# A change to a kernel

A Trainium2 kernel in raw Bass. Each change is traced through the code before it is run; then its result is given, and at the end why.

## The inputs

From the reference program:

~~~python
D_MODEL = 1024
BATCH = 1
SEQ = 256
DEPTH = 2
HEAD_DIM = 64
ATTN_Q_HEADS = 8
ATTN_KV_HEADS = 2
ATTN_GROUP = ATTN_Q_HEADS // ATTN_KV_HEADS
ATTN_WIDTH = ATTN_Q_HEADS * HEAD_DIM
ATTN_KV_WIDTH = ATTN_KV_HEADS * HEAD_DIM
WINDOW = 128
ATTN_BLOCK = 128
RWKV_HEADS = 8
RWKV_WIDTH = RWKV_HEADS * HEAD_DIM
DECAY_LORA = 64
ICLR_LORA = 64
GATE_LORA = 128
RWKV_SIZES = (RWKV_WIDTH, RWKV_WIDTH, RWKV_WIDTH, DECAY_LORA, ICLR_LORA, GATE_LORA)
RWKV_COLS = sum(RWKV_SIZES)
RWKV_LN_EPS = 64e-5
RET_HEADS = 8
RET_WIDTH = RET_HEADS * HEAD_DIM
RET_CHUNK = 128
ROPE_BASE = 10000.0
N_BRANCH = 3
IN_SIZES = (ATTN_WIDTH, ATTN_KV_WIDTH, ATTN_KV_WIDTH, RWKV_COLS,
            RET_WIDTH, RET_WIDTH, RET_WIDTH, RET_WIDTH, N_BRANCH * D_MODEL)
IN_WIDTH = sum(IN_SIZES)
D_FF = -((-8 * D_MODEL) // (3 * 256)) * 256
NORM_EPS = 1e-6
DEPTH_2 = 1
MIX_WIDTH = D_MODEL
MLSTM_WIDTH = MIX_WIDTH // 2
MLSTM_HEADS = 4
MLSTM_HEAD_DIM = MLSTM_WIDTH // MLSTM_HEADS
MLSTM_CHUNK = 128
def setup_inputs(seed=0):
    out = dict(first_inputs(seed))
    for name, value in second_inputs(seed + 1).items():
        if name != "x":
            out[name + "_2"] = value
    return out
def setup_inputs(seed=0):
    import zlib
    import numpy as np
    out = dict(_drawn_inputs(seed))
    spreads = {}
    factors = {'attn_q_norm_g': 8.0,
     'attn_k_norm_g': 8.0,
     'attn_sinks': 29.424,
     'rwkv_w2': 8.0,
     'rwkv_k_k': 7.343,
     'rwkv_k_a': 4.51,
     'rwkv_lnx_g': 4.644,
     'rwkv_lnx_b': 4.991,
     'b_ada_2': 2.696,
     'g_mix_2': 5.49,
     'conv_qk_b_2': 34.292,
     'mlstm_norm_g_2': 8.0,
     'conv_hy_b_2': 3.012,
     'hy_freq_2': 5.851,
     'hyena_norm_g_2': 8.0,
     'g_ffn_2': 5.645,
     'g_final_2': 8.007}
    for name, (base, spread) in spreads.items():
        noise = np.random.default_rng([zlib.crc32(name.encode()), seed]).standard_normal(out[name].shape)
        drawn = base * np.exp(spread * noise) if base else spread * noise
        out[name] = jnp.asarray(drawn.astype(out[name].dtype))
    for name, factor in factors.items():
        out[name] = (out[name] * factor).astype(out[name].dtype)
    return out
~~~

## The kernel

This version passes the check below. Parts that the changes do not touch are left out, as marked.

~~~python
import math
from contextlib import ExitStack
import numpy as np
import concourse.bass as bass
import concourse.mybir as mybir
from concourse.alu_op_type import AluOpType as ALU
F32 = mybir.dt.float32
U32 = mybir.dt.uint32
F32R = mybir.dt.float32r
ACT = mybir.ActivationFunctionType
AX = mybir.AxisListType.X
P = 128
# ... lines 13 to 17 left out
HD = 64
HEADS = 8
# ... lines 20 to 29 left out
B_AK, B_AV, B_R, B_K, B_V, B_LORA, B_GD, B_AQ, B_RQ, B_RK, B_RV, B_RG, B_GATE = (
# ... lines 31 to 67 left out
BLOCK = 1 << BASE_LEVEL
# ... lines 69 to 74 left out
def part_count(l, n, half=1):
    before = sum(2 if m in TILED else 1 for m in SPLIT if m < n)
    return FIRST_PARTS - 1 + PARTS * l + before + (half + 1 if n in TILED else 1)
def low_count(l, n, half=1):
    return part_count(l, n, half) + (half if (l, n) == (0, 1) else l > 0 or n > 1)
# ... lines 80 to 100 left out
def layer_constants():
# ... lines 102 to 106 left out
    half = HD // 2
    same = p // HD == f // HD
    c[:, C_PERM:C_PERM + P] = np.where(same & (p == f + half), -1.0, 0) + np.where(same & (p == f - half), 1.0, 0)
    for kv in range(2):
        c[:, C_DUP + kv * P:C_DUP + (kv + 1) * P] = p == kv * HD + f % HD
    inv = (1.0 / (np.float32(10000.0) ** (np.arange(half, dtype=np.float32) * np.float32(2.0) / HD))).astype(np.float32)
    ang = np.arange(T, dtype=np.float32)[None, :] * inv[:, None]
    c[:, C_COS:C_COS + T] = np.tile(np.cos(ang), (P // half, 1))
    c[:, C_SIN:C_SIN + T] = np.tile(np.sin(ang), (P // half, 1))
# ... lines 116 to 176 left out
def build(nc, io):
    ctx = ExitStack()
    with ctx:
# ... lines 180 to 204 left out
        PS = ctx.enter_context(nc.psum_tensor("PS", [P, 8, 512], F32))
# ... lines 206 to 240 left out
        GT, Y = w_(7168, HB, T), w_(8192, HB, T)
# ... lines 242 to 313 left out
        def bank(l, q):
# ... lines 315 to 358 left out
        HSE, HE, HTE, YE = flat(32), flat(34), flat(36), flat(38)
# ... lines 360 to 368 left out
        E2F = w_(0, 4, T)
# ... lines 370 to 388 left out
        names2 = """two_loaded f_hid f_arg f_sin f_abs f_win f_h f_filt f_sum kf_ready kf_out
            sq2 ss2 std2 h2_ready act2 dve2 conv_ready conv_act gate_rows ln_rows rows_ready em_rows
            m_tr m_out m_s m_em m_emo m_arg m_exp m_w m_num m_h
            z_tr z_out u2_ready yf_ready yt_ready z_ready2 r_sq r_ss r_std r_rs r_wide cat_ready
# ... lines 393 to 396 left out
        S = {n: again[i - 1] if 0 < i <= len(again) else sem(n) for i, n in enumerate(names2)}
        (two_loaded, f_hid, f_arg, f_sin, f_abs, f_win, f_h, f_filt, f_sum, kf_ready, kf_out,
         sq2, ss2, std2, h2_ready, act2, dve2, conv_ready, conv_act, gate_rows, ln_rows, rows_ready, em_rows,
         m_tr, m_out, m_s, m_em, m_emo, m_arg, m_exp, m_w, m_num, m_h,
         z_tr, z_out, u2_ready, yf_ready, yt_ready, z_ready2, r_sq, r_ss, r_std, r_rs, r_wide, cat_ready,
# ... lines 402 to 414 left out
        def second_sync(sp, load, by_rows):
            for n in range(TWO_SLOTS):
# ... lines 417 to 420 left out
                else:
                    sp.wait_ge(block_done, BASE2 + 12 + 2 * ((n - 8) // 2))
                s = n % RING
                if n < 8:
                    at, cols = IN2_ORDER[n]
                    by_rows(io["w_in_2"][0][:, at:at + cols], s, cols)
                else:
                    s, half = out_place(n - 8), n % 2
                    by_rows(io["w_out_2"][0][:, 256 * (n - 8):256 * (n - 7)], s, 256, ring[:, s, 2048 * half:2048 * (half + 1)])
            def expert_load(e, n, m):
                if n < 8:
                    w = io[("w_gate_2", "w_up_2")[n // 4]][0][e]
                    rows = 2
                    w = w[rows * P * (n % 4):rows * P * (n % 4 + 1), :]
                else:
                    rows = 4
                    w = io["w_down_2"][0][e][rows * P * (n - 8):rows * P * (n - 7), :]
                sp.dma_start(expert_slot(m), w.rearrange("(p r) n -> p (r n)", r=rows)).then_inc(place_full(m), 16)
            def expert_half(e, dh, m):
                for d in (2, 3):
                    w = io["w_down_2"][0][e][4 * P * d:4 * P * (d + 1), 512 * dh:512 * (dh + 1)]
                    sp.dma_start(expert_slot(m)[:, 2048 * (d - 2):2048 * (d - 1)].rearrange("p (r n) -> p r n", n=512),
                                 w.rearrange("(p r) n -> p r n", r=4)).then_inc(place_full(m), 16)
            for m in range(PAIR * EXPERT_SLOTS):
                if m == 1:
                    sp.wait_ge(block_done, BASE2 + 16)
                elif m == 2:
                    sp.wait_ge(yt_ready, 4)
                elif m == 5:
                    sp.wait_ge(r_ss, 2)
                elif m == 6:
                    sp.wait_ge(block_done, BASE2 + 18)
                elif m == 7:
                    sp.wait_ge(block_done, BASE2 + 20)
                elif m > 2 * RING_E:
                    sp.wait_ge(expert_slots, EXPERT_SLOTS + m - RING_E + 1)
                    sp.sem_inc(slot_freed, 1)
                elif m > EXTRA:
                    sp.wait_ge(expert_slots, EXPERT_SLOTS + m - RING_E)
                    sp.sem_inc(slot_freed, 1)
                if m == EXTRA:
                    w = io["w_down_2"][0][0][0:4 * P, :].rearrange("(p h r) n -> h p (r n)", h=2, r=2)
                    sp.dma_start(extra[0], w[0]).then_inc(con_loaded, 16)
                    sp.dma_start(extra[1], w[1]).then_inc(con_loaded, 16)
                else:
                    expert_load(m // EXPERT_SLOTS, m % EXPERT_SLOTS, first_slot(m))
            with sp.Fori(1, EXPERTS // PAIR - 1) as pair:
                for m in range(PAIR * EXPERT_SLOTS):
                    sp.wait_ge(expert_slots, PAIR * EXPERT_SLOTS * pair + EXPERT_SLOTS + m - RING_E + 1)
                    sp.sem_inc(slot_freed, 1)
                    expert_load(PAIR * pair + m // EXPERT_SLOTS, m % EXPERT_SLOTS, m)
            for m in range(PAIR * EXPERT_SLOTS):
                sp.wait_ge(expert_slots, EXPERT_SLOTS * (EXPERTS - PAIR) + EXPERT_SLOTS + m - RING_E + 1)
                sp.sem_inc(slot_freed, 1)
                e, n = EXPERTS - PAIR + m // EXPERT_SLOTS, m % EXPERT_SLOTS
                if e == EXPERTS - 1 and n >= 10:
                    expert_half(e, n - 10, m)
                else:
                    expert_load(e, n, m)
            y = io["yT"].rearrange("(k p) t -> p k t", p=P)
            for n, last in enumerate(OUT_ENDS):
                k = slice(OUT_ENDS[n - 1] + 1 if n else 0, last + 1)
                sp.wait_ge(h2_ready, 2 * KD + 1 + n)
                sp.dma_start(y[:, k, :], hT[:, k, :]).then_inc(out_done, 16)
            sp.wait_ge(out_done, 16 * len(OUT_ENDS))
        def second_pool(pool):
            pool.wait_ge(layer_go, LAYERS)
        def second_tensor(pe):
            nt = nc.tensor
            def token_sums(bank, x, lo=0, hi=2, last=2):
                for t in range(TT):
                    for k in range(lo, hi):
                        mm = nt.matmul(PS[:, bank + t, 0:1], x[:, k, P * t:P * (t + 1)], ones[:, 0:1], start=(k == 0), stop=(k == last - 1))
                return mm
            def token_rows(bank):
# ... lines 496 to 507 stand in the diff
                    for t in range(TT):
                        c, at = TT * b + t, T * (b % 2) + P * t
                        mm = nt.transpose(PS[:, bank + b // 2, at:at + P], G_STAT[:, c:c + 1].broadcast_to([P, P]), ident)
                mm.then_inc(r_wide, 1)
            def product(q, weight, moving, kn, n_blocks=2, m=P, scaled=None):
                if q >= 2:
                    if q - 2 < 16:
                        pe.wait_ge(act2, q - 1)
                    else:
                        pe.wait_ge(dve2, q - 17)
                for b in range(n_blocks):
                    for k in range(kn):
                        if b == 0 and scaled is not None:
                            pe.wait_ge(h2_ready, scaled + k + 1)
                        mm = nt.matmul(PS[0:m, q % 2, T * b:T * (b + 1)], weight(b, k), moving(k), start=(k == 0), stop=(k == kn - 1))
                mm.then_inc(block_done, 1)
            def project(lo, hi, scaled=None):
                for q in range(lo, hi):
                    n, half = q // 2, q % 2
                    s, cols = n % RING, IN2_ORDER[n][1]
                    if half == 0:
                        pe.wait_ge(ring_full[s], FULL2 + 32 * (n // RING + 1))
                    m = cols // 4
                    product(q, lambda b, k: ring[:, s, cols * k + m * (2 * half + b):cols * k + m * (2 * half + b + 1)],
                            lambda k: hT[:, k, :], KD, 2, m, scaled)
            def filter_tiles(lo, hi):
                for i in range(lo, hi):
                    c, t = i // 2, i % 2
                    if i >= 2:
                        pe.wait_ge(f_filt, i - 1)
                    nt.matmul(PS[:, 4 + i % 2, :], ARG[:, P * t:P * (t + 1)], HYW3[0:64, 512 * c:512 * (c + 1)], start=True, stop=True)\
                        .then_inc(f_h, 1)
            def filter_spectra(lo, hi):
                for i in range(lo, hi):
                    o, s, kt = i // 4, i // 2 % 2, i % 2
                    if i >= 4:
                        pe.wait_ge(kf_out, i - 3)
                    for t in range(TT):
                        mm = nt.matmul(PS[:, 4 + i % 4, :], CS[:, t, s, P * kt:P * (kt + 1)], FILT[:, t, 2 * o + s, :], start=(t == 0), stop=(t == 1))
                    mm.then_inc(kf_ready, 1)
            def project_beside_filters():
                project(0, 1, 0)
                pe.wait_ge(two_loaded, 9 * 16)
                nt.matmul(PS[0:64, 3, 0:T], hyw1, c2[0:33, D_Z:D_Z + T], start=True, stop=True).then_inc(f_hid, 1)
                project(1, 2)
                pe.wait_ge(f_sin, 1)
                nt.matmul(PS[0:64, 3, T:2 * T], hyw2, ARG, start=True, stop=True).then_inc(f_hid, 1)
                project(2, 3)
                pe.wait_ge(f_sin, 2)
                for n in range(4):
                    filter_tiles(2 * n, 2 * n + 2)
                    project(3 + n, 4 + n)
                pe.wait_ge(f_sum, 2)
                filter_spectra(0, 4)
                project(7, 8)
                filter_spectra(4, 8)
            def mlstm():
                pe.wait_ge(act2, 8)
                pe.wait_ge(kf_out, 6)
                for t in range(TT):
                    for b in range(H2):
                        mm = nt.transpose(PS[:, 4 + t, P * b:P * (b + 1)], proj[:, 8 + b, P * t:P * (t + 1)], ident)
                mm.then_inc(m_tr, 1)
                project(8, 9)
                pe.wait_ge(m_out, 2)
                pe.wait_ge(rows_ready, 2)
                for d in range(2):
                    for t in range(TT):
                        at = 4 * (2 * d + t)
                        mm = nt.transpose(PS[:, 5, at:at + 4], AA[0:H2, d, P * t:P * (t + 1)], ident[0:H2, 0:H2])
                mm.then_inc(m_tr, 1)
                pe.wait_ge(em_rows, 1)
                pe.wait_ge(conv_act, 1)
                pe.wait_ge(kf_out, 8)
                for h in range(H2):
                    if h:
                        pe.wait_ge(m_h, h)
                    sel = c2[0:H2, D_SEL + P * h:D_SEL + P * (h + 1)]
                    nt.matmul(PS[:, 3, :], sel, NM[0:H2, :, :].rearrange("p a b -> p (a b)"), start=True, stop=True)
                    nt.matmul(PS[:, 4, :], sel, EMR[0:H2, :, :].rearrange("p a b -> p (a b)"), start=True, stop=True).then_inc(m_em, 1)
                    for j in range(TT):
                        mm = nt.matmul(PS[:, 2, T * j:T * (j + 1)], QK2[:, 4 + h, P * j:P * (j + 1)], QK2[:, h, :], start=True, stop=True)
                    mm.then_inc(m_s, 1)
                    project(9 + 2 * h, 10 + 2 * h)
                    pe.wait_ge(m_w, h + 1)
                    for d in range(2):
                        for j in range(TT):
                            nt.matmul(PS[:, 5, T * d:T * (d + 1)], VT2[:, j, P * h:P * (h + 1)], E2[:, d, j, :], start=(j == 0), stop=(j == 1))
                    for d in range(2):
                        for j in range(TT):
                            mm = nt.matmul(PS[:, 6, T * d:T * (d + 1)], ones, E2[:, d, j, :], start=(j == 0), stop=(j == 1))
                    mm.then_inc(m_num, 1)
                    if h < H2 - 1:
                        project(10 + 2 * h, 11 + 2 * h)
            def out_loaded(n):
                pe.wait_ge(ring_full[out_place(n)], out_full(n))
            def out_part(q, b, lo, hi):
                n = q - 16
                for k in range(lo, hi):
                    at = 2048 * (n % 2) + 256 * k + P * b
                    mm = nt.matmul(PS[:, OUT_BANK[n], T * b:T * (b + 1)], ring[:, out_place(n), at:at + P], hT[:, k, :],
                                   start=(k == 0), stop=(k == KD - 1))
                return mm
            def hyena():
                for o in range(2):
                    if o == 0:
                        pe.wait_ge(z_conv, 1)
                        pe.wait_ge(act2, 15)
                    for t in range(TT):
                        for i, b in enumerate((0, 2, 1, 3)):
                            if o and t == 0 and i % 2 == 0:
                                pe.wait_ge(z_ready2, i // 2 + 1)
                            bk = 6 + t if o else (7, 0)[t]
                            mm = nt.transpose(PS[:, bk, P * b:P * (b + 1)], HX2[:, 8 + b, P * t:P * (t + 1)], ident)
                        mm.then_inc(z_tr, 1)
                    def spectrum(kt, t):
                        pe.wait_ge(z_out, 2 * o + t + 1)
                        for s in range(2):
                            mm = nt.matmul(PS[:, 2 + 2 * kt + s, :], CS[:, t, s, P * kt:P * (kt + 1)], ZTOK[:, t, :], start=(t == 0), stop=(t == 1))
                        return mm
                    for kt in range(TT):
                        if kt == 1:
                            pe.wait_ge(cat_ready if o else m_h, 1 if o else H2)
                        spectrum(kt, 0)
                        spectrum(kt, 1).then_inc(u2_ready, 1)
                    def back(b, lo, hi):
                        for n in range(lo, hi):
                            mm = nt.matmul(PS[:, YT_BANK[b], 0:T], YF[:, n // 2, n % 2, P * b:P * (b + 1)], CI[:, n // 2, n % 2, :],
                                           start=(n == 0), stop=(n == 3))
                        return mm
                    pe.wait_ge(yf_ready, TT * o + 1)
                    for b in (0, 2, 1, 3):
                        back(b, 0, 2)
                    if o == 0:
                        pe.wait_ge(r_sq, 1)
                        four_columns(2, E2F, r_ss)
                    else:
                        out_loaded(0)
                        out_part(16, 0, 0, 4)
                    pe.wait_ge(yf_ready, TT * o + 2)
                    for half in range(2):
                        back(half, 2, 4)
                        back(half + 2, 2, 4).then_inc(yt_ready, 1)
                    if o == 0:
                        four_rows(4, 1)
                for k in range(KD):
                    nt.matmul(PS[:, 5, 0:EXPERTS], mod[:, 24 + k:25 + k].broadcast_to([P, P]), wrt[:, k, :], start=(k == 0), stop=(k == KD - 1))
                for odd in range(2):
                    for half in range(2):
# ... lines 657 to 663 stand in the diff
                    return ring[:, out_place(n), at:at + P]
                pe.wait_ge(act2, 16)
                out_loaded(1)
                out_part(17, 0, 0, 4)
                four_rows(6, 2)
                for k in range(4, KD):
                    pe.wait_ge(cat_ready, k - 2)
                    out_part(16, 0, k, k + 1)
                out_part(16, 1, 0, KD).then_inc(block_done, 1)
                out_part(17, 0, 4, KD)
                out_part(17, 1, 0, KD).then_inc(block_done, 1)
                for n in (2, 3):
                    out_loaded(n)
                    product(16 + n, lambda b, k: weight(n, b, k), lambda k: hT[:, k, :], KD)
            YB = [6, 7, 0, 1]
            def zero_banks(chosen):
                for b in chosen:
                    for t in range(TT):
                        mm = nt.matmul(PS[:, b, T * t:T * (t + 1)], ZERO, con[:, 0:T], start=True, stop=False, skip_group_check=True)
                return mm
            def route():
                for k in range(KD):
                    pe.wait_ge(h2_ready, KD + k + 1)
                    for t in range(TT):
                        mm = nt.matmul(PS[:, 2 + t, 0:EXPERTS], TOKENS[:, k, P * t:P * (t + 1)], wrt[:, k, :], start=(k == 0), stop=(k == KD - 1))
                mm.then_inc(rt_logit, 1)
                pe.wait_ge(sq2, 3)
                token_sums(6, SQ2).then_inc(ss2, 1)
                def turned_tokens(lo, hi):
                    for i in range(lo, hi):
                        t, g = i // 2, i % 2
                        for b in range(4):
                            mm = nt.transpose(PS[:, 4 + i, P * b:P * (b + 1)], TOKENS[:, 4 * g + b, P * t:P * (t + 1)], ident)
                        mm.then_inc(tok2, 1)
                turned_tokens(0, 2)
                pe.wait_ge(rt_prob, 1)
                for t in range(TT):
                    mm = nt.transpose(PS[0:EXPERTS, 3, P * t:P * (t + 1)], LOG[:, t, :], ident)
                mm.then_inc(rt_tr, 1)
                turned_tokens(2, 4)
                pe.wait_ge(topk_done, 1)
                pe.wait_ge(dve2, 4)
                zero_banks(YB[2:3])
                pe.wait_ge(diag_ready, 1)
                nt.matmul(PS[:, 3, :], ones[0:EXPERTS, :], DIAG[0:EXPERTS, :], start=True, stop=True).then_inc(row_ready, 1)
                pe.wait_ge(topk_done, 2)
                for a in range(2):
                    mm = nt.matmul(PS[:, 2, EXPERTS * a:EXPERTS * (a + 1)], REP[:, a, :, :].rearrange("p a b -> p (a b)"),
                                   ident[0:EXPERTS, 0:EXPERTS], start=True, stop=True)
                mm.then_inc(ix_ready, 1)
                pe.wait_ge(tok2_low, 4)
            def gather(lo, hi):
                for k in range(lo, hi):
                    if k >= 4:
                        pe.wait_ge(xs_out, k - 3)
                    for n in range(2 * TT):
                        part, t = (tok_high, tok_low)[n % 2], n // 2
                        if k == 0 and n % 2 == 0:
                            pe.wait_ge(pick_ready, t + 1)
                        mm = nt.matmul(PS[:, 4 + k % 4, :], part[:, t, 2 * P * (k // 2) + k % 2:2 * P * (k // 2 + 1):2], PICK[:, t, :], start=(n == 0), stop=(n == 2 * TT - 1))
                    mm.then_inc(xs_psum, 1)
            def hidden(x, pair, m, n=None):
                n, w = m % EXPERT_SLOTS if n is None else n, expert_slot(m)
                pe.wait_ge(place_full(m), expert_full(pair, m))
                for kk in range(2):
                    k = 2 * (n % 4) + kk
                    for j in range(4):
                        mm = nt.matmul(PS[32 * j:32 * j + 32, 2 + n // 4, :], x(k),
                                       w[:, F_E * kk + 512 * j:F_E * kk + 512 * (j + 1)], start=(k == 0), stop=(k == KD - 1))
                mm.then_inc(expert_slots, 1)
            def turned(e):
                pe.wait_ge(he_ready, e + 1)
                for c in range(4):
                    mm = nt.transpose(PS[:, 4, P * c:P * (c + 1)], HE[:, c::4], ident)
                mm.then_inc(ht_ready, 1)
                pe.wait_ge(ht_out, e + 1)
            def down_products(d, w):
                for dh in range(2):
                    for c in range(4):
                        mm = nt.matmul(PS[32 * c:32 * c + 32, 5 - dh, :], HTE[:, P * c + 32 * d:P * c + 32 * (d + 1)],
                                       w(D * c + 512 * dh), start=(d == 0), stop=(d == 3))
                mm.then_inc(expert_slots, 1)
            def down(pair, m):
# ... lines 747 to 760 left out
            def scatter(lo, hi):
                for b in range(lo, hi):
                    src = (YE, YE2)[b // 4]
                    mm = nt.matmul(PS[:, YB[b // 2], T * (b % 2):T * (b % 2 + 1)], src[:, P * (b % 4):P * (b % 4 + 1)], GE,
# ... lines 765 to 837 left out
        def second_scalar(act):
# ... lines 839 to 847 left out
            def four_roots(n):
                act.wait_ge(r_ss, n)
# ... lines 850 to 853 left out
            def proj_out(lo, hi):
                for q in range(lo, hi):
                    act.wait_ge(block_done, BASE2 + q + 1)
                    at = IN2_BLOCKS[q // 2]
                    for b in range(2):
                        if at is None:
# ... lines 860 to 866 left out
                    ins.then_inc(act2, 1)
# ... lines 868 to 914 left out
            for o in range(2):
# ... lines 916 to 918 left out
                if o == 0:
                    act.wait_ge(m_h, H2)
                    na.activation(E2F, HS2, ACT.Square).then_inc(r_sq, 1)
# ... lines 922 to 955 left out
        def second_vector(dve):
# ... lines 957 to 1002 left out
            def conv(dst, src, w, b, lo, hi, blocks):
                tap = lambda i, j: p2[:, w + blocks * j + i:w + blocks * j + i + 1]
                u = lambda i: proj[:, src + i, :]
# ... lines 1006 to 1015 left out
                if src == 0:
# ... lines 1017 to 1019 left out
            def mlstm():
# ... lines 1021 to 1023 left out
                dve.wait_ge(act2, 6)
                nv.scalar_tensor_tensor(lf, f, -1.0, f, ALU.mult, ALU.max).then_inc(gate_rows, 1)
                conv(QK2, 0, P2_CQW, P2_CQB, 0, 8, 8)
                dve.wait_ge(conv_ready, 1)
                link(nv.memset(zer, 0.0))
                dve.wait_ge(ln_rows, 2)
                link(nv.scalar_tensor_tensor(lf, f, 0.0, lf, ALU.min, ALU.subtract))
                link(nv.tensor_tensor_scan(bb[:, 0, :], zer[:, 0, :], lf[:, 0, :], 0.0, ALU.add, ALU.add))
                link(nv.tensor_tensor_scan(bb[:, 1, ::-1], zer[:, 0, :], lf[:, 1, ::-1], 0.0, ALU.add, ALU.add))
                link(nv.tensor_tensor(aa, i_, bb, ALU.subtract))
                link(nv.tensor_tensor_scan(nm[:, 0, :], zer[:, 0, :], aa[:, 0, :], NEG, ALU.add, ALU.max))
                nv.tensor_tensor_scan(nm[:, 1, ::-1], zer[:, 0, :], aa[:, 1, ::-1], NEG, ALU.add, ALU.max).then_inc(rows_ready, 1)
                dve.wait_ge(rows_ready, 1)
                link(nv.tensor_tensor(emr, bb, nm, ALU.add))
                nv.tensor_scalar(nm, nm, -1.0, None, ALU.mult).then_inc(rows_ready, 1)
                dve.wait_ge(rows_ready, 2)
                dve.wait_ge(m_out, 3)
                e1 = E2.rearrange("p d j t -> p (d j t)")
                for h in range(H2):
                    dve.wait_ge(m_em, h + 1)
                    for d in range(2):
                        for j in range(TT):
                            ins = nv.tensor_scalar(E2[:, d, j, :], PS[:, 3, T * d:T * (d + 1)], ACOL[:, d, j, h:h + 1], 0.0, ALU.add, ALU.min)
                    ins.then_inc(m_arg, 1)
                    dve.wait_ge(m_exp, h + 1)
                    link(nv.tensor_tensor(e1, e1, MASK2, ALU.mult))
                    dve.wait_ge(m_s, h + 1)
                    e3 = E2.rearrange("p d j t -> p d (j t)")
                    nv.scalar_tensor_tensor(e3, PS[:, 2, :].unsqueeze(1).broadcast_to([P, 2, 512]), DH2 ** -0.5, e3, ALU.mult, ALU.mult)\
                        .then_inc(m_w, 1)
                    lo, hi = max(4 * h - 2, 0), min(4 * h + 2, 12)
                    dve.wait_ge(act2, 8 + hi // 2)
                    conv(HX2, 16, P2_CHW, P2_CHB, lo, hi, 12)
                    if h == H2 - 1:
                        dve.sem_inc(z_conv, 1)
                    dve.wait_ge(m_num, h + 1)
                    dve.wait_ge(m_emo, h + 1)
                    ems = EMS.rearrange("p a b -> p (a b)")
                    num = NUM.rearrange("p a b -> p (a b)")
                    link(nv.scalar_tensor_tensor(num, PS[:, 6, :], -1.0, ems, ALU.mult, ALU.max))
                    link(nv.tensor_tensor(num, PS[:, 6, :], num, ALU.max))
                    link(nv.reciprocal(num, num))
                    link(nv.tensor_tensor(num, PS[:, 5, :], num, ALU.mult))
                    nv.tensor_tensor(HS2[:, h, :], NUM[:, 0, :], NUM[:, 1, :], ALU.add).then_inc(m_h, 1)
            def group_roots(n):
                dve.wait_ge(r_std, n)
                nv.reciprocal(G_STAT, G_STAT).then_inc(r_rs, 1)
            def group_norm(n, x, gain, at, gate):
                dve.wait_ge(r_wide, n)
                wide = banks((4, 6)[n - 1], 2, 4, T)
                for b in range(4):
                    ins = nv.scalar_tensor_tensor(hT[:, at + b, :], x[:, b, :], p2[:, gain + b:gain + b + 1], wide[:, b, :], ALU.mult, ALU.mult)
                    if gate is None:
                        ins.then_inc(cat_ready, 1)
                if gate is not None:
                    link(ins)
                    nv.tensor_tensor(hT[:, at:at + 4, :], hT[:, at:at + 4, :], gate, ALU.mult).then_inc(cat_ready, 1)
            def hyena():
                z = HX2[:, 8:12, :]
                dve.wait_ge(m_h, H2)
                for o in range(2):
                    for kt in range(TT):
                        dve.wait_ge(u2_ready, TT * o + kt + 1)
                        x, f = PS[:, 2 + 2 * kt:4 + 2 * kt, :], KF[:, kt, o, :, :]
                        for n, (a, b) in enumerate(((0, 0), (1, 1), (0, 1), (1, 0))):
                            ins = nv.tensor_tensor(TMP[:, n, :], x[:, a, :], f[:, b, :], ALU.mult)
                        link(ins)
                        nv.tensor_tensor(YF[:, kt, 0, :], TMP[:, 0, :], TMP[:, 1, :], ALU.subtract)
                        nv.tensor_tensor(YF[:, kt, 1, :], TMP[:, 2, :], TMP[:, 3, :], ALU.add).then_inc(yf_ready, 1)
                        dve.wait_ge(yf_ready, TT * o + kt + 1)
                    if o == 0:
                        group_roots(1)
                    for half in range(2):
                        dve.wait_ge(yt_ready, 2 * o + half + 1)
                        for b in (half, half + 2):
                            ins = nv.scalar_tensor_tensor(z[:, b, :], z[:, b, :], p2[:, P2_HBIAS + 4 * o + b:P2_HBIAS + 4 * o + b + 1],
                                                          PS[:, YT_BANK[b], 0:T], ALU.mult, ALU.add)
                        link(ins)
                        zh = z[:, half::2, :]
# ... lines 1103 to 1111 stand in the diff
                group_roots(2)
                group_norm(2, z, P2_HN, 4, None)
            def residual(n, signal, gate, bank):
                for b in range(2):
                    k = 2 * n + b
                    ins = nv.scalar_tensor_tensor(xT[:, k, :], PS[:, bank, T * b:T * (b + 1)], mod[:, gate + k:gate + k + 1], xT[:, k, :],
                                                  ALU.mult, ALU.add)
                ins.then_inc(signal, 1)
            def low_tokens(lo, hi):
                for i in range(lo, hi):
                    t, c = i // 2, slice(512 * (i % 2), 512 * (i % 2) + 512)
                    dve.wait_ge(tok2_out, i + 1)
                    nv.scalar_tensor_tensor(tok_low[:, t, c], PS[:, 4 + i, :], N_STAT[:, t:t + 1], tok_high[:, t, c].bitcast(F32),
                                            ALU.mult, ALU.subtract).then_inc(tok2_low, 1)
            def route():
                m, s = ST4[:, 0:TT], ST4[:, TT:2 * TT]
                wide = lambda a: a.unsqueeze(2).broadcast_to([P, TT, EXPERTS])
                link(token_roots(2))
                dve.wait_ge(rt_logit, 1)
                for t in range(TT):
                    ins = nv.scalar_tensor_tensor(LOG[:, t, :], PS[:, 2 + t, 0:EXPERTS], N_STAT[:, t:t + 1], LOG_SHIFT, ALU.mult, ALU.add)
                link(ins)
                link(nv.tensor_reduce(m, LOG, AX, ALU.max))
                nv.tensor_tensor(LOG, LOG, wide(m), ALU.subtract).then_inc(rt_max, 1)
                nv.memset(ZERO, 0.0)
                dve.wait_ge(rt_exp, 1)
                link(nv.tensor_reduce(s, LOG, AX, ALU.add))
                link(nv.reciprocal(s, s))
                nv.tensor_tensor(LOG, LOG, wide(s), ALU.mult).then_inc(rt_prob, 1)
                low_tokens(0, 1)
                dve.wait_ge(rt_tr, 1)
                link(nv.tensor_copy(AFF, PS[0:EXPERTS, 3, 0:T]))
                groups = CAP // 8
                for g in range(groups):
                    v, ix = VAL[:, 8 * g:8 * g + 8], IDXU[:, 8 * g:8 * g + 8].bitcast(U32)
                    link(nv.max(v, AFF))
                    ins = nv.max_index(ix, v, AFF)
                    if g < groups - 1:
                        link(ins)
                        ins = nv.match_replace(AFF, v, AFF, -1.0)
                    if g == groups - 2:
                        ins.then_inc(topk_done, 1)
                        dve.wait_ge(topk_done, 1)
                    else:
                        link(ins)
                link(nv.tensor_copy(IDXF, IDXU.bitcast(U32)))
                eye = ident[0:EXPERTS, 0:EXPERTS].unsqueeze(2).broadcast_to([EXPERTS, EXPERTS, CAP])
                nv.tensor_tensor(DIAG[0:EXPERTS, :].rearrange("p (e s) -> p e s", s=CAP), eye,
                                 IDXF.unsqueeze(1).broadcast_to([EXPERTS, EXPERTS, CAP]), ALU.mult).then_inc(diag_ready, 1)
                for a, src in enumerate((IDXF, VAL)):
                    ins = nv.tensor_copy(REP[:, a, :, :], src.unsqueeze(1).broadcast_to([EXPERTS, 4, CAP]))
                ins.then_inc(topk_done, 1)
                low_tokens(1, 4)
                dve.wait_ge(row_ready, 1)
                for t in range(TT):
                    nv.tensor_scalar(PICK[:, t, :], PS[:, 3, :], c3[:, D_TOK - D_WORK + t:D_TOK - D_WORK + t + 1], None, ALU.is_equal)\
                        .then_inc(pick_ready, 1)
            def gained(lo, hi):
                for k in range(lo, hi):
                    if k % 2 == 0:
                        dve.wait_ge(moe_sum, k // 2 + 1)
                    ins = nv.tensor_scalar(hT[:, k, :], xT[:, k, :], p2[:, P2_GFIN + k:P2_GFIN + k + 1], None, ALU.mult)
                link(ins)
            def experts():
                iota = c3[:, 0:T]
                def stage(e):
                    dve.wait_ge(expert_slots, EXPERT_SLOTS * e + 8)
                    nv.tensor_scalar(XSE.rearrange("p k s -> p (k s)"), XS[:, e, :, :].rearrange("p k s -> p (k s)"), 1.0, None, ALU.mult)\
                        .then_inc(xs_staged, 1)
                def gates(e):
                    dve.wait_ge(scattered, e + 1)
                    at = bass.ts(e, 1)
                    nv.tensor_scalar(GE, iota, IG[:, 0, at], IG[:, 1, at], ALU.is_equal, ALU.mult).then_inc(ge_ready, 1)
                    dve.wait_ge(expert_slots, EXPERT_SLOTS * e + EXPERT_SLOTS + 8)
                    dve.wait_ge(hs_ready, e + 1)
                    nv.tensor_tensor(HE, HSE, PS[:, 3, :], ALU.mult).then_inc(he_ready, 1)
# ... lines 1188 to 1235 left out
        def _(sp):
            def load(slot, pieces):
                for dst, src in pieces:
                    sp.dma_start(dst, src).then_inc(ring_full[slot], 16)
            def by_rows(w, slot, cols, place=None):
                place = ring[:, slot, :] if place is None else place
# ... lines 1242 to 1306 left out
        def _(pe):
# ... lines 1308 to 1313 left out
            def ada(l, n):
# ... lines 1315 to 1317 left out
                for k in range(KD):
                    j = 32 * (k % 4)
                    mm = nt.matmul(PS[j:j + 32, bank(l, q), :], cond[:, k, 32 - n:64 - n], ring[:, s, 512 * k:512 * (k + 1)],
                                   start=(k < 4), stop=(k >= 4))
                mm.then_inc(block_done, 1)
            def ada_columns(l):
                taken(l, Q_COLS)
                pe.wait_ge(dve_taken, taken_at(l, Q_ADA[-1]))
                for b in range(4):
                    mm = nt.matmul(PS[:, bank(l, Q_COLS), N_ADA * b:N_ADA * (b + 1)], mod_rows[:, P * b:P * (b + 1)], con[:, C_SEL:C_SEL + N_ADA],
                                   start=True, stop=True)
                mm.then_inc(block_done, 1)
            def product(l, q, weight, moving, kn, n_blocks=2):
                taken(l, q)
                for b in range(n_blocks):
                    for k in range(kn):
                        mm = nt.matmul(PS[:, bank(l, q), T * b:T * (b + 1)], weight(b, k), moving(k), start=(k == 0), stop=(k == kn - 1))
                mm.then_inc(block_done, 1)
            def first_tile():
                xu_h, xu_l = XU[0]
                for b in range(2):
                    out = PS[:, bank(0, 0), T * b:T * (b + 1)]
# ... lines 1340 to 1353 left out
            def first_product(l, i, q, n, weight):
# ... lines 1355 to 1361 left out
                for b in range(2):
                    out = PS[:, bank(l, q), T * b:T * (b + 1)]
# ... lines 1364 to 1380 left out
            def split_product(l, q, n, weight, high_x, low_x, kn, n_blocks=2, low_at=None, last_at=None):
# ... lines 1382 to 1384 left out
                for b in range(n_blocks):
                    out = PS[:, bank(l, q), T * b:T * (b + 1)]
                    late = b == 0 and low_at is not None
                    for k in range(kn):
                        c = weight(b, k)
                        if last_at is not None and k in (0, kn - 4):
                            pe.wait_ge(dve_taken, taken_at(l, q - 3 if k == 0 else q - 1))
                        if last_at is not None and k == kn - 2:
# ... lines 1393 to 1407 left out
            def tile_part(l, q, b):
                n = q // 2
                out, w = PS[:, bank(l, q), T * b:T * (b + 1)], ring_low[:, n % RING, :]
# ... lines 1411 to 1451 left out
            def head_columns(bank, src, blocks, signal):
                for b in range(blocks):
                    for t in range(TT):
                        c = 2 * (TT * b + t)
                        mm = nt.matmul(PS[:, bank, c:c + 2], src[:, b, P * t:P * (t + 1)], bd[:, 0:P:HD], start=True, stop=True)
                mm.then_inc(signal, 1)
            def head_rows(bank, wide, blocks, signal):
                for b in range(blocks):
                    for t in range(TT):
                        at = T * (b % 2) + P * t
                        mm = nt.transpose(PS[:, bank + b // 2, at:at + P], wide[:, b, P * t:P * (t + 1)], ident)
                mm.then_inc(signal, 1)
            def head_sums(bank, src, signal):
                for n in range(2):
                    mm = nt.matmul(PS[:, bank + n, :], bd, src[:, 2 * n:2 * n + 2, :].rearrange("p a b -> p (a b)"), start=True, stop=True)
                mm.then_inc(signal, 1)
# ... lines 1468 to 1493 left out
            def rwkv_decayed():
                pe.wait_ge(gram_in, 1)
                for n, src in enumerate((AT, KK)):
                    for b in range(HB):
                        mm = nt.transpose(PS[:, 6 + n, P * b:P * (b + 1)], src[:, b, 0:P], ident)
# ... lines 1499 to 1694 left out
            def mix(l, br, lo, hi):
                src, at, ready = ((proj, B_AQ, oa_out), (Y, 0, ob_ready), (proj, B_RQ, oc_ready))[br]
# ... lines 1697 to 1700 left out
                for i in range(lo, hi):
                    product(l, Q_MIX[br][i], lambda b, k: ring[:, s, D * k + P * (2 * i + b):D * k + P * (2 * i + b + 1)],
                            lambda k: src[:, at + k, :], HB)
            def first_out(l):
# ... lines 1705 to 1707 left out
                for b in range(2):
                    out = PS[:, bank(l, q), T * b:T * (b + 1)]
# ... lines 1710 to 1787 left out
        def _(act):
            na = nc.scalar
            def proj_out(l, lo, hi):
                for q in range(lo, hi):
# ... lines 1792 to 1797 left out
                    na.activation(proj[:, 2 * q:2 * q + 2, :].rearrange("p a b -> p (a b)"), PS[:, bank(l, q), :], f).then_inc(act_taken, 1)
# ... lines 1799 to 1907 left out
            def ffn(l):
                for n in range(N_FFN // 2):
# ... lines 1910 to 1912 left out
                    else:
# ... lines 1914 to 1916 left out
                        na.activation(SILU[:, n % 2, :], PS[:, bank(l, Q_FFN), :], ACT.Silu).then_inc(act_taken, 1)
# ... lines 1918 to 2004 left out
        def _(dve):
# ... lines 2006 to 2016 left out
            def second_lows(half):
                lo, hi = 256 * half, 256 * half + 256
# ... lines 2019 to 2053 left out
            def norm(gain, high_x, low_x, ready, between):
# ... lines 2055 to 2058 left out
                if between is not None:
# ... lines 2060 to 2062 left out
            def scaled_tile(l, q):
                dve.wait_ge(block_done, done(l, q))
                nv.tensor_tensor(proj[:, 2 * q:2 * q + 2, :], banks(bank(l, q), 1, 2, T), rstd_wide, ALU.mult).then_inc(dve_taken, 1)
            def token_shift(l, at, blocks):
                q = (at + blocks - 1) // 2
# ... lines 2068 to 2070 left out
                raw, shift = proj[:, at:at + blocks, :], SHIFT[:, at - B_R:at - B_R + blocks, :]
                nv.tensor_tensor(shift[:, :, 1:T], raw[:, :, 0:T - 1], raw[:, :, 1:T], ALU.subtract)
                link(nv.tensor_scalar(shift[:, :, 0:1], raw[:, :, 0:1], -1.0, None, ALU.mult))
                for b in range(blocks):
# ... lines 2075 to 2127 left out
            def diagonal_blocks(lo, hi):
                dve.wait_ge(l_taken, GROUPS)
                for n in range(lo, hi):
                    c = slice(BLOCK * n, BLOCK * (n + 1))
                    src = LM[c, :, c].rearrange("p u c -> p c u").unsqueeze(2).broadcast_to([BLOCK, BLOCK, 2, TT * HEADS])
                    nv.transpose(LP[c, :, :], src)
# ... lines 2134 to 2164 left out
            def ada_rows(l, n):
                dve.wait_ge(block_done, done(l, Q_ADA[n]))
                rows = PS[:, bank(l, Q_ADA[n]), :]
# ... lines 2168 to 2172 left out
            def ada_columns(l):
                dve.wait_ge(block_done, done(l, Q_COLS))
                m = MOD2[:, l, :, :]
                nv.tensor_tensor(m, PS[:, bank(l, Q_COLS), 0:4 * N_ADA].rearrange("p (n b) -> p n b", b=N_ADA), m, ALU.add).then_inc(dve_taken, 1)
# ... lines 2177 to 2317 left out
            def mix(l, br, lo, hi):
                for i in range(lo, hi):
# ... lines 2320 to 2323 left out
                    ps = banks(bank(l, q), 1, 2, T)
# ... lines 2325 to 2339 left out
            def residual(l, q0, n, blocks, next_slots, m, gain):
                for i in range(n):
                    dve.wait_ge(block_done, done(l, q0 + i))
                    x = xT[:, blocks * i:blocks * (i + 1), :]
                    nv.tensor_tensor(x, x, banks(bank(l, q0 + i), 1, blocks, T), ALU.add).then_inc(dve_taken, 1)
                    dve.wait_ge(dve_taken, taken_at(l, q0 + i))
                    if gain is not None:
                        for k in range(blocks * i, blocks * (i + 1)):
                            unscaled_high(m, k, gain)
                        if blocks == 2 or i % 2:
                            square(blocks * i // 2)
                        for k in range(blocks * i, blocks * (i + 1)):
# ... lines 2352 to 2363 left out
            def ffn(l):
                for n in range(N_FFN // 2):
# ... lines 2366 to 2368 left out
                    if n == 0:
                        nv.tensor_tensor(x, banks(bank(l, Q_FFN + 1), 1, 2, T), rstd_wide, ALU.mult).then_inc(dve_taken, 1)
# ... lines 2371 to 2373 left out
                    else:
                        dve.wait_ge(act_taken, taken_at(l, Q_FFN + 2 * n))
                        nv.tensor_tensor(x, banks(bank(l, Q_FFN + 1), 1, 2, T), silu, ALU.mult).then_inc(dve_taken, 1)
# ... lines 2377 to 2399 left out
            for l in range(LAYERS):
# ... lines 2401 to 2435 left out
                nv.tensor_tensor(SILU[:, 0, :].rearrange("p (a b) -> p a b", b=T), banks(bank(l, Q_FFN), 1, 2, T), rstd_wide, ALU.mult)\
# ... lines 2437 to 2450 left out
def kernel(**inputs):
# ... lines 2452 to 2455 left out
    blocks = lambda m: np.ascontiguousarray(m.reshape(KD, P, -1).transpose(1, 0, 2))
    one_more = lambda layers: np.stack(layers + [np.zeros_like(layers[0])])
    arrays["xT"] = blocks(a["x"][0].T)
# ... lines 2459 to 2462 left out
    arrays["router"] = blocks(a["w_router_2"][0])
# ... lines 2464 to 2477 left out
~~~

## The check

Each version is built for the chip and then run in the instruction-level simulator with its race detector on. The run must end, and the outputs must be finite and agree with the reference within bounds. A version can fail by a data race, a semaphore race, a deadlock, NaN or inf, wrong values, a read of memory that it has not written, or a refusal by the build. The simulator fills memory that was never written with NaN and refuses most reads of bytes that still belong to an earlier tile.

## Change 1, to the kernel above

~~~diff
--- before.py
+++ after.py
@@ -496,12 +496,13 @@
                 for t in range(TT):
                     mm = nt.transpose(PS[:, bank, T + P * t:T + P * (t + 1)], N_STAT[:, t:t + 1].broadcast_to([P, P]), ident)
                 mm.then_inc(ss2, 1)
-            def four_columns(bank, src, signal):
-                for b in range(4):
+            def four_columns(bank, src, signal, blocks=(0, 1, 2, 3)):
+                for b in blocks:
                     for t in range(TT):
                         c = TT * b + t
                         mm = nt.matmul(PS[:, bank, c:c + 1], src[:, b, P * t:P * (t + 1)], ones[:, 0:1], start=True, stop=True)
-                mm.then_inc(signal, 1)
+                if signal is not None:
+                    mm.then_inc(signal, 1)
             def four_rows(bank, n):
                 pe.wait_ge(r_rs, n)
                 for b in range(4):
@@ -657,7 +658,9 @@
                         c = EXPERTS + 4 * odd
                         nt.matmul(PS[64 * half:64 * half + 64, 5, c:c + 4], ident[:, odd::2], mod[:, 24 + half:32:2], start=True, stop=True)
                 pe.wait_ge(r_sq, 2)
-                four_columns(2, E2F, r_ss)
+                four_columns(2, E2F, None, (0, 2))
+                pe.wait_ge(r_sq, 3)
+                four_columns(2, E2F, r_ss, (1, 3))
             def out():
                 def weight(n, b, k):
                     at = 2048 * (n % 2) + 256 * k + P * b
@@ -1103,9 +1106,7 @@
                         nv.tensor_tensor(zh, zh, HX2[:, 4 * o + half:4 * o + 4:2, :], ALU.mult).then_inc(z_ready2, 1)
                         dve.wait_ge(z_ready2, 2 * o + half + 1)
                         if o:
-                            ins = nv.tensor_tensor(E2F[:, half::2, :], zh, zh, ALU.mult)
-                            if half:
-                                ins.then_inc(r_sq, 1)
+                            nv.tensor_tensor(E2F[:, half::2, :], zh, zh, ALU.mult).then_inc(r_sq, 1)
                     if o == 0:
                         dve.wait_ge(act2, 16)
                         group_norm(1, HS2, P2_MN, 0, proj[:, 12:16, :])
~~~

### Trace

1. The diff, in order.
 - Hunk 1: `four_columns` takes `blocks=(0, 1, 2, 3)` and increments only when `signal is not None`. It touches `PS[:, bank, c:c+1]`, `src[:, b, ...]` and the signal.
 - Hunk 2: the second call on bank 2 is split. Wait `r_sq` 2, then blocks (0, 2) with no signal; wait `r_sq` 3, then blocks (1, 3) with `r_ss`.
 - Hunk 3: in the Vector `hyena`, for `o == 1`, both square writes to `E2F[:, half::2, :]` increment `r_sq`; before, only the one at `half == 1` did.

2. Hunk 1, the other printed caller. For `o == 0` the call is `four_columns(2, E2F, r_ss)`. The third positional argument is still the signal and `blocks` takes the default, so b runs 0, 1, 2, 3, and t runs 0, 1. The columns are c = 0 to 7, and the matmul at c = 7 increments `r_ss` to 1. Nothing changes there.

3. Hunk 2, the columns. For blocks (0, 2), c = TT*b + t gives 0, 1, 4, 5. For blocks (1, 3), it gives 2, 3, 6, 7. Together they are the same eight columns. Each matmul has `start=True, stop=True`. Could a later start damage an earlier column? The Trainium skill's PSUM page says that such a start clears the written bits over the bank and quadrants, not the data. No column here accumulates over two matmuls, so columns 0, 1, 4, 5 keep their values.

4. The counts of `r_sq`. Scalar: `na.activation(E2F, HS2, ACT.Square).then_inc(r_sq, 1)` under `o == 0` takes it to 1. Vector, `o == 1`: half 0 takes it to 2, half 1 takes it to 3. Tensor waits are 1 (`o == 0`), 2 and 3. The total meets the last wait exactly. The allocation through `again` is partly left out, but the name keeps its place in `names2`, and no printed line other than these uses it.

5. Can Vector's new increment meet the `o == 0` wait for 1 wrongly? Before Vector gets to `o == 1`, it ran `group_roots(1)`, which waits `r_std` 1. That follows `four_roots`, whose printed first line waits `r_ss`; `r_ss` 1 comes from the Tensor matmuls issued after `pe.wait_ge(r_sq, 1)`. So the wait for 1 was passed long before the count becomes 2. The waits for 2 and 3 are met by two increments of one engine in queue order, with further Vector instructions and waits on `yt_ready` and `z_ready2` between them. The half-1 increment may land before Tensor looks at 2, which only makes the count larger; the half-0 write is the earlier one in a strict FIFO queue and carries its own increment. No ambiguous meeting is found.

6. Data in E2F. Half 0: `E2F[:, 0::2, :]` is blocks 0 and 2, read by Tensor after 2. Half 1: `E2F[:, 1::2, :]` is blocks 1 and 3, read after 3. While Tensor reads 0 and 2, Vector writes 1 and 3: disjoint bytes. If the split had been (0, 1) and (2, 3) it would race; the strides match the tuples. The input `zh` is complete first, since `dve.wait_ge(z_ready2, 2 * o + half + 1)` stands before the square at z_ready2 3 and 4.

7. Overwriting the old squares: the `o == 0` reads of E2F end before `r_ss` 1, and the chain of step 5 puts them before Vector's write at `o == 1`. This order is the same as before the diff.

8. PSUM bank 2 now gets Tensor writes while Vector is still in half 1. Does Vector read bank 2 then? In half 1 it reads `PS[:, YT_BANK[b], 0:T]` for b = 1 and 3, and the table is in an omitted line. The printed order settles it: for `o == 0`, `back(b, 0, 2)` opens all four sums, then `four_columns(2, E2F, r_ss)` starts in bank 2, then `back(..., 2, 4)` continues with `start=False`. A start in bank 2 would clear the bits of a sum held there and lose its first two terms. The intact version gives right values, so bank 2 is in no entry of `YT_BANK`.

9. Other readers of bank 2 around the earlier point. Vector's `x = PS[:, 2 + 2 * kt:4 + 2 * kt, :]` at kt = 0 reads banks 2 and 3; it ends before `yf_ready` 3, which Tensor waits with `pe.wait_ge(yf_ready, TT * o + 1)` before `back`. At kt = 1 the banks are 4 and 5. Scalar's first read of the sums in bank 2 preceded `r_std` 1, and its second waits `r_ss` 2, which comes only after blocks (1, 3). The z transposes at `o == 1` use banks 6 and 7, so their copies stay off bank 2.

10. Does an open Tensor sum sit in bank 2 at the new point? `out_part(16, 0, 0, 4)` leaves `PS[:, OUT_BANK[0], 0:T]` open before this call, and continues at k = 4 after it. The same bit-clearing argument excludes bank 2: the former call also started there in between. Router matmuls beside it are on bank 5.

11. `r_ss` 2 is raised once, by the block 3, t = 1 matmul. Does it still vouch for blocks 0 and 2? The skill's TensorE page states that matmuls start and complete in program order, so the silent group is finished as well. This covers Scalar's `four_roots` read of all eight columns, and `sp.wait_ge(r_ss, 2)` at m == 5 before an expert load that may reuse memory.

12. Deadlock. Tensor's wait for 2 needs Vector half 0, which needs `yt_ready` 3; the wait for 3 needs half 1 and `yt_ready` 4. Both are raised by `back(half + 2, 2, 4).then_inc(yt_ready, 1)` before the router matmuls and before these waits. holds for both counts: Vector between the halves waits only for `yt_ready` and for its own earlier instructions (`z_ready2` and `link`). `group_roots(2)` waits `r_std` 2, which follows `r_ss` 2, after both waits. No cycle appears.

13. Operands: the square keeps its SBUF views and only gains an increment on an instruction that completes normally; the matmuls keep their shapes. No space is added.

14. Weighing: the riskiest access is the early Tensor write of bank 2 beside Vector's half-1 reads. It is closed by `four_columns(2, E2F, r_ss)` at `o == 0` standing within open `back` sums, which excludes bank 2 from `YT_BANK`. Block tuples, counts and completion order agree, so the version is expected to pass.

Verdict before the run: it passes the check (chance of passing: 95 in 100).

### Result

The version passed the check.

## Why change 1 passed

A near version failed with a data race:

~~~text
PsumBankConflict: PSUM bank conflict (core 0): PE WRITE(PS) and the earlier DVE READ(PS) both use PSUM bank 1, partitions 0-31, and nothing orders them: the earlier instruction is DVE instruction #1084 and engine PE is only synchronized with DVE instructions through #1082.
[cut]
~~~

From that version to this one:

~~~diff
--- before.py
+++ after.py
@@ -660,7 +660,4 @@
                 pe.wait_ge(r_sq, 2)
                 four_columns(2, E2F, None, (0, 2))
-                pe.wait_ge(act2, 16)
-                out_loaded(1)
-                out_part(17, 0, 0, 4)
                 pe.wait_ge(r_sq, 3)
                 four_columns(2, E2F, r_ss, (1, 3))
@@ -669,4 +666,7 @@
                     at = 2048 * (n % 2) + 256 * k + P * b
                     return ring[:, out_place(n), at:at + P]
+                pe.wait_ge(act2, 16)
+                out_loaded(1)
+                out_part(17, 0, 0, 4)
                 four_rows(6, 2)
                 for k in range(4, KD):
~~~

The change moves Tensor's entry to the bank 2 sums forward to `pe.wait_ge(r_sq, 2)`, which now covers only Vector's half 0. Half 1 still reads `PS[:, YT_BANK[b], 0:T]` for b = 1 and 3. Between the waits for 2 and 3, Tensor writes only bank 2, through `four_columns(2, E2F, None, (0, 2))`. At `o == 0` the same kind of write stands between `back(b, 0, 2)` and `back(half, 2, 4)`, so bank 2 can hold none of those open sums.

The near version put `out_part(17, 0, 0, 4)` between the two waits. Its `act2` and `out_loaded(1)` waits order nothing against Vector's half 1. The message names a PE write and an earlier DVE read on bank 1, with PE synchronized through #1082 while the read is #1084; likely these are `OUT_BANK[1]` and a half-1 read of `YT_BANK`, whose values are not printed.

Here `pe.wait_ge(r_sq, 3)` comes first. Half 1's square raises that count after its PSUM reads and `z_ready2` 4. The deciding rule, from the message and the Trainium skill's PSUM page, is that accesses of two engines to one bank and quadrant must be ordered.

The trace in hindsight. The forecast was right. Step 8 decided it for bank 2, with steps 6 and 11 closing the squares and `r_ss`. One gap remains: no step follows `out_part(17, 0, 0, 4)`, the next Tensor write after the waits. Before the change `r_sq` 2 covered both halves; afterwards only `r_sq` 3 does, and the near run shows that the difference matters. Step 14's riskiest access misses this. Steps 5 and 12 rest partly on the left-out body of `four_roots`, step 9 on left-out Scalar reads, and step 4 on the reuse through `again`. The pass settles those doubts for the simulator; a chip is not run.

To carry over. When a semaphore count is split so that the old value covers only half of another engine's work, list every later Tensor write up to the new wait, and check that each one's PSUM bank is not still read by the unfinished half.
